# Delta-rule and attention mixer followed by a top-4 expert layer

A Trainium2 kernel in raw Bass, and a series of changes to it. Each change is traced through the code, then its result is given.

The kernel takes 256 tokens through a conditioned norm, a chunked gated delta-rule path and a causal softmax attention path, mixes the two, and then applies a 32-expert top-4 feed-forward layer. The sync queue streams weights through a ring of slots, six in the mixer and sixteen for the experts, and each slot has its own `landed` semaphore and is refilled only after its use has been counted. The tensor engine works in eight PSUM banks, the scalar engine runs table functions and copies, the vector engine runs elementwise work and routing, and gpsimd issues small loads. Hand-written semaphores order the engines, and `settle()` makes the vector engine wait for its own chained instructions. The expert part loops over `J` jobs of 64 slots, where `gather()` selects tokens by matmul from a three-part bf16 split held in `hb`.

## The inputs

The reference program's inputs, by name, type and shape:

~~~text
x: float32 [1, 256, 1024]
c: float32 [1, 1024]
w_ada: float32 [1, 1024, 6144]
b_ada: float32 [1, 6144]
g_pre_mix: float32 [1, 1024]
g_post_mix: float32 [1, 1024]
g_pre_ffn: float32 [1, 1024]
g_post_ffn: float32 [1, 1024]
w_in: float32 [1, 1024, 5640]
conv_w: float32 [1, 4, 1536]
a_log: float32 [1, 4]
dt_bias: float32 [1, 4]
g_dn_out: float32 [1, 128]
w_br_a: float32 [1, 512, 1024]
w_br_b: float32 [1, 512, 1024]
w_o: float32 [1, 1024, 1024]
w_router: float32 [1, 1024, 32]
b_router: float32 [1, 32]
w_gu: float32 [1, 32, 1024, 2048]
b_gu: float32 [1, 32, 2048]
w_down: float32 [1, 32, 1024, 1024]
b_down: float32 [1, 32, 1024]
~~~

## The kernel

This version passes the check below. Parts that the changes do not touch are left out, as marked.

~~~python
import numpy as np
import concourse.bass as bass
from concourse import mybir
from contextlib import ExitStack
F32 = mybir.dt.float32
BF16 = mybir.dt.bfloat16
I32 = mybir.dt.int32
ALU = mybir.AluOpType
ACT = mybir.ActivationFunctionType
AX = mybir.AxisListType
P = 128
D = 1024
S = 256
NT = S // P
KD = D // P
HD = 128
H = 4
W = H * HD
CHUNK = 64
TAPS = 4
HALF_ROPE = HD // 8
NE = 32
TOPK = 4
F = 1024
KF = F // P
SLOTS = 64
MAXJ = NE + S * TOPK // SLOTS
JC = MAXJ + 1
EPS = 1e-6
LIMIT = 7.0
ALPHA = 1.702
NEG = -1e30
BLK = 256
UNIT = KD * BLK
GU_UNITS = KD
DN_UNITS = KF // 2
UPE = GU_UNITS + DN_UNITS
RING = 16
ROW_BANK = (6, 7, 0, 1)
BIAS_BANK = (2, 4, 5, 6)
GROUP = 4
LAPS = GROUP * UPE // RING
OWN = 12
MIX_RING = 6
CONST = {}
_at = 0
# ... lines 47 to 52 left out
NCONST = _at
def shape_constants():
    c = np.zeros((P, NCONST), np.float32)
    def put(name, value):
        a, n = CONST[name]
        c[:value.shape[0], a:a + n] = value
# ... lines 59 to 88 left out
def build(nc, A, out):
    ctx = ExitStack()
    with ctx:
        def sb(name, shape, dt=F32):
            return ctx.enter_context(nc.sbuf_tensor(name, shape, dt))
        def sem(name):
            return ctx.enter_context(nc.semaphore(name))
        B = [ctx.enter_context(nc.psum_tensor(f"bank{i}", [P, 512], F32)) for i in range(8)]
# ... lines 97 to 111 left out
        def const(name):
            a, n = CONST[name]
            return cst[:, a:a + n]
# ... lines 115 to 125 left out
        def scratch(at, n):
            return ring[:, scr + at:scr + at + n]
        TW = H * HD
# ... lines 129 to 135 left out
        def tile(buf, t):
            return buf[:, t * TW:(t + 1) * TW]
        def head(buf, t, h):
            return buf[:, t * TW + h * HD:t * TW + (h + 1) * HD]
        def small(a, n):
            return sm[:, a:a + n]
# ... lines 142 to 168 left out
        bdn = mbx[:, 2 * D:3 * D]
        lv = const("level")
        posj = lv[:, 0:2 * NT * JC]
        sgat = lv[:, 256:256 + NT * SLOTS // 2].bitcast(BF16)
        GF, GM, SH2, G2 = (mod[:, i * D:(i + 1) * D] for i in range(4))
        gpm, gpf, gqf = (mbx[:, i * D:(i + 1) * D] for i in range(3))
        names = """const_in x_in small_in wba_in x2_in rows_in modb_in bdn_in silu_c zeros sq_x ss_x ssx_e rt_x col_ps h_ok
            unit_used proj conv ract a_read sq_k ss_ps ss_e rtn qk_n ba_ps ba_sb bat_ps ax axe g_ok cum_ps
            cum_a cum_v tr_ps ktok gcb_ps dt_v dt_a egb_a bb_ps kk_ps lt_v qk_v l_ps t1_v a_ps m_v x_ps tt_v
            uw_ps uw_a ws_ps vn_v o_ps o_a st_ps s_v ro_a ro_v ot_ps oa_v rope_v sc_ps mx_v p_a pn_v pt_ps
            pt_a ob_ps ob_a mod_a mod_v ya_ps ya_v mix_ps mix_a mix_q xss hss hb0 xsr x1 h2 hb1 h2t_ps h2t lg_ps lg_v ex_a
            sel_v pos_ps pos_v cnt_v jt_ps oh_v job_ps tab_v y0_ps y0_v zero_b selg gat xg_a gu_a gu_v
            trn g_rdy sg_rdy act_v ctr c_a y_a sc accd fss fsr fo out_d vch ach scratch_dead bgu_in
# ... lines 182 to 188 left out
        USE = {name: i for i, name in enumerate(plan)}
        IN_COLS = {"q": 0, "k": 512, "v": 1024, "z": 1536, "mq": 2056, "mk": 2568, "mv": 3080, "g": 3592}
# ... lines 191 to 204 left out
        NU = len(units)
        assert NU % MIX_RING == 0
        ROUNDS = NU // MIX_RING
        def reader(name):
            kind = name[:-1]
            if kind in ("q", "k", "v"):
                return "conv"
            return {"M": "mod_a", "s": "mx_v", "t": "pt_a", "o": "ob_a"}.get(kind, "a_read")
        def read_count(use):
            return sum(reader(n) == reader(plan[use]) for n in plan[:use + 1])
        def slot(i):
            if i < OWN:
                return ring[:, i * UNIT:(i + 1) * UNIT]
            return (hT[:, :], rows[:, :], mod[:, D:3 * D], mod[:, 3 * D:5 * D])[i - OWN]
        def landed_count(g):
            return 16 * (g // RING + 1) + (16 * ROUNDS if g % RING < MIX_RING else 0)
        def unit_source(i):
            kind, c = units[i]
            if kind in ("bra", "brb"):
                return A["w_br_a" if kind == "bra" else "w_br_b"][:, c:c + 512].rearrange("(k p) n -> p k n", p=P)
            w = A[{"ada": "w_ada", "in": "w_in", "o": "w_o"}[kind]]
            return w[:, c:c + BLK].rearrange("(k p) n -> p k n", p=P)
        block = ctx.enter_context(nc.Block())
        @block.sync
        def _(sp):
            for i in range(NU):
                if i >= MIX_RING:
                    sp.wait_ge(s["unit_used"], i - MIX_RING + 1)
                v = slot(i % MIX_RING).rearrange("p (k n) -> p k n", k=4 if units[i][0][:2] == "br" else KD)
                sp.dma_start(v, unit_source(i)).then_inc(landed[i % MIX_RING], 16)
                if i == 0:
                    sp.dma_start(wba[:, :].rearrange("p (k n) -> p k n", k=KD),
                                 A["w_in"][:, 2048:2056].rearrange("(k p) n -> p k n", p=P)).then_inc(s["wba_in"], 16)
            def load(e, g):
                u, dst = g % UPE, slot(g % RING)
                if u < GU_UNITS:
                    src = A["w_gu"][bass.ds(e, 1), u * P:(u + 1) * P, :].rearrange("e p n -> p (e n)")
                else:
                    v = u - GU_UNITS
                    src = A["w_down"][bass.ds(e, 1), v * 2 * P:(v + 1) * 2 * P, :].rearrange("e (f p) n -> p (e f) n", p=P)
                    dst = dst.rearrange("p (f n) -> p f n", f=2)
                sp.dma_start(dst, src).then_inc(landed[g % RING], 16)
            def group(e0, g0):
                last = None
                for g in range(g0, GROUP * UPE):
                    before = g - RING
                    de, u = before // UPE, before % UPE
                    if de != last:
                        jobs = sp.value_load(table[0:1, bass.ds(e0 + (de + 1), 1)], min_val=1, max_val=MAXJ)
                        last = de
                    sp.wait_ge(used[u], jobs)
                    load(e0 + g // UPE, g)
            for g in range(RING):
                if g < MIX_RING:
                    sp.wait_ge(s["unit_used"], NU - MIX_RING + g + 1)
                elif g == MIX_RING:
                    sp.wait_ge(s["scratch_dead"], 1)
                elif g == OWN:
                    sp.wait_ge(s["lg_ps"], NT)
                elif g == OWN + 1:
                    sp.wait_ge(s["x1"], NT)
                elif g == OWN + 2:
                    sp.wait_ge(s["h2"], 4)
                load(g // UPE, g)
            sp.wait_ge(s["tab_v"], 1)
            group(0, RING)
            with sp.Fori(1, NE // GROUP) as n:
                group(n * GROUP, 0)
            for t in range(NT):
                sp.wait_ge(s["fo"], t + 1)
                sp.dma_start(out[t * P:(t + 1) * P, :], xs[:, t * D:(t + 1) * D]).then_inc(s["out_d"], 16)
            sp.wait_ge(s["out_d"], 16 * NT)
        @block.gpsimd
        def _(pool):
            pool.memset(silc, 0.0).then_inc(s["zeros"], 1)
            pool.wait_ge(s["proj"], 4)
            pool.dma_start(cst[:, 2 * P:], A["cst"][:, 2 * P:]).then_inc(s["const2_in"], 16)
            for i, c in enumerate((2048, 3072, 4096, 5120)):
                pool.dma_start(mod[:, (i + 1) % 4 * D:((i + 1) % 4 + 1) * D], A["b_ada"][0:1, c:c + D].partition_broadcast(P)).then_inc(s["modb_in"], 16)
            for t in range(NT):
                pool.dma_start(xs[:, t * D:(t + 1) * D], A["x"][t * P:(t + 1) * P, :]).then_inc(s["x2_in"], 16)
            pool.dma_start(rbr, A["b_router"][0:1, :].partition_broadcast(P)).then_inc(s["x2_in"], 16)
            pool.dma_start(wrt[:, :].rearrange("p (k n) -> p k n", k=KD),
                           A["w_router"].rearrange("(k p) n -> p k n", p=P)).then_inc(s["x2_in"], 16)
            pool.wait_ge(s["ob_a"], H)
            for i, n in enumerate(("g_post_mix", "g_pre_ffn", "g_post_ffn")):
                pool.dma_start(mbx[:, i * D:(i + 1) * D], A[n][0:1, :].partition_broadcast(P)).then_inc(s["rows_in"], 16)
            pool.wait_ge(s["mod_v"], 4)
            pool.memset(mbx[:, 2 * D:3 * D], 0.0).then_inc(s["zero_b"], 1)
            pool.wait_ge(s["zero_b"], 1)
            pool.dma_start(bdn[0:NE, :], A["b_down"]).then_inc(s["bdn_in"], 16)
            pool.dma_start(bgu, A["b_gu"]).then_inc(s["bgu_in"], 16)
        def bank(kind, n):
            return B[USE[f"{kind}{n}"] % 2][:, :]
        def turns(name):
            return sum(n[:-1] not in ("s", "t", "o") for n in plan[:USE[name] + 1])
        @block.scalar
        def _(act):
            def turn_done(kind, n):
                act.wait_ge(s["proj"], turns(f"{kind}{n}"))
            act.dma_start(hTk, A["xT"].rearrange("(k p) t -> p k t", p=P)).then_inc(s["x_in"], 16)
            act.dma_start(col[:, 0:81], A["columns"]).then_inc(s["small_in"], 16)
            act.dma_start(cst[:, 0:2 * P], A["cst"][:, 0:2 * P]).then_inc(s["const_in"], 16)
            act.dma_start(alog, A["a_log"][0:1, :].partition_broadcast(P)).then_inc(s["small_in"], 16)
            act.dma_start(dtb, A["dt_bias"][0:1, :].partition_broadcast(P)).then_inc(s["small_in"], 16)
            act.wait_ge(s["small_in"], 16 * 3)
            act.wait_ge(s["zeros"], 1)
            act.activation(silc.rearrange("p (k n) -> p k n", n=32)[:, :, 0], ccol, ACT.Silu).then_inc(s["silu_c"], 1)
            act.wait_ge(s["x_in"], 16)
            act.activation(rows[:, :], hT[:, :], ACT.Square).then_inc(s["sq_x"], 1)
            act.wait_ge(s["ssx_e"], 1)
            act.activation(rmsb, rmsb, ACT.Sqrt).then_inc(s["rt_x"], 1)
            act.activation(alog, alog, ACT.Exp).then_inc(s["ach"], 1)
            act.wait_ge(s["ss_x"], 1)
            for q in range(4):
                turn_done("c", q)
                act.activation(rows[:, q * 512:(q + 1) * 512], bank("c", q), ACT.Copy).then_inc(s["a_read"], 1)
            def silu_conv(n):
                dst = (kT, kT, qT, qT, vT, vT)[n][:, (n % 2) * 512:(n % 2) * 512 + 512]
                act.wait_ge(s["conv"], n + 1)
                act.activation(dst, dst, ACT.Silu).then_inc(s["ract"], 1)
            def square_norm(which):
                src = kT if which == 0 else qT
                if which == 1:
                    act.wait_ge(s["ss_ps"], 1)
                act.wait_ge(s["ract"], 2 * which + 2)
                act.activation(squares[:, 0:1024], src, ACT.Square).then_inc(s["sq_k"], 1)
            def root_norm(which):
                r = rnorm[:, which * 1024:(which + 1) * 1024]
                act.wait_ge(s["ss_e"], which + 1)
                act.activation(r, r, ACT.Sqrt).then_inc(s["rtn"], 1)
# ... lines 336 to 360 left out
            def decay_exp(t):
                act.wait_ge(s["dt_v"], t + 1)
                if t == 0:
                    act.wait_ge(s["ss_ps"], 2)
                act.activation(tile(egb, t), B[6][:, :], ACT.Exp).then_inc(s["egb_a"], 1)
                act.activation(tile(DT, t), tile(DT, t), ACT.Exp).then_inc(s["dt_a"], 1)
# ... lines 367 to 380 left out
            def copy_rotary(n):
                kind = ("mq", "mk")[n // 2]
                turn_done(kind, n % 2)
                dst = (mq, mk)[n // 2][:, (n % 2) * 512:(n % 2) * 512 + 512]
                act.activation(dst, bank(kind, n % 2), ACT.Copy).then_inc(s["a_read"], 1)
            def copy_v(n):
                turn_done("mv", n)
                for t in range(NT):
                    ins = act.activation(mv[:, t * TW + n * BLK:t * TW + (n + 1) * BLK],
                                         bank("mv", n)[:, t * BLK:(t + 1) * BLK], ACT.Copy)
                ins.then_inc(s["a_read"], 1)
            def gate_sig(n):
                turn_done("g", n)
                act.activation(gv[n // 4][:, (n % 4) * 512:(n % 4) * 512 + 512], bank("g", n),
                               ACT.Sigmoid).then_inc(s["a_read"], 1)
# ... lines 396 to 400 left out
            def mod_row(q):
                if q >= 4:
                    turn_done("M", q - 3 if q % 2 == 0 else q - 4)
                turn_done("r", q)
                act.activation(rows[:, (q % 4) * 512:(q % 4) * 512 + 512], bank("r", q), ACT.Copy).then_inc(s["a_read"], 1)
            act.wait_ge(s["col_ps"], 1)
            after = {name: i for i, name in enumerate(plan)}
            for name in sorted(["r0", "r1", "mv0", "r2", "r3", "mv1", "r4", "g0", "r5", "g1", "r6", "r7", "g2"], key=after.get):
# ... lines 409 to 414 left out
            def softmax_exp(h):
                p = prob[:, (h % 2) * 768:(h % 2) * 768 + 384]
                act.wait_ge(s["mx_v"], h + 1)
                act.activation(p[:, 0:128], p[:, 0:128], ACT.Exp, bias=mstat[:, 0:1], scale=HD ** -0.5, accum_out=mstat[:, 2:3]).then_inc(s["p_a"], 1)
                act.activation(p[:, 128:384], p[:, 128:384], ACT.Exp, bias=mstat[:, 1:2], scale=HD ** -0.5, accum_out=mstat[:, 3:4]).then_inc(s["p_a"], 1)
            def softmax_copies(h):
                pt = prob[:, (h % 2) * 768 + 384:(h % 2) * 768 + 768]
                act.wait_ge(s["pt_ps"], h + 1)
                act.activation(pt, bank("t", h)[:, 0:384], ACT.Copy).then_inc(s["pt_a"], 1)
                act.wait_ge(s["ob_ps"], h + 1)
                act.activation(obT[:, h * S:(h + 1) * S], bank("o", h)[:, 0:S], ACT.Copy).then_inc(s["ob_a"], 1)
            def out_copy(n):
                t, r0 = n // 2, CHUNK * (n % 2)
                act.wait_ge(s["o_ps"], n + 1)
                act.activation(tile(otok, t)[r0:r0 + CHUNK, :], B[2 + t][r0:r0 + CHUNK, :], ACT.Copy).then_inc(s["o_a"], 1)
# ... lines 430 to 439 left out
            for n in range(4):
# ... lines 441 to 445 left out
                if n == 0:
                    act.wait_ge(s["ya_v"], KD)
                for t in range(NT):
                    ins = act.activation(gv[1][:, (NT * n + t) * BLK:(NT * n + t + 1) * BLK], B[n % 2][:, t * BLK:(t + 1) * BLK],
                                         ACT.Square, accum_out=ssum[:, 4 * t + n:4 * t + n + 1])
                ins.then_inc(s["mix_q"], 1)
            act.wait_ge(s["xsr"], 1)
            act.activation(rsc[:, 0:2], ssum[:, 10:12], ACT.Sqrt).then_inc(s["xss"], 1)
            for t in range(NT):
                act.wait_ge(s["x1"], t + 1)
                act.activation(hT[:, t * D:(t + 1) * D], xs[:, t * D:(t + 1) * D], ACT.Square,
                               accum_out=ssum[:, 12 + t:13 + t]).then_inc(s["hss"], 1)
                act.wait_ge(s["xsr"], t + 2)
                act.activation(rsc[:, 4 + t:5 + t], ssum[:, 14 + t:15 + t], ACT.Sqrt).then_inc(s["hss"], 1)
            for t in range(NT):
                a = slice(t * D, (t + 1) * D)
                if t == 0:
                    act.wait_ge(s["h2"], 2)
                    act.activation(hb[:, 0, t, :], gv[0][:, a], ACT.Copy).then_inc(s["hb0"], 1)
                for q in range(2):
                    act.wait_ge(s["h2t_ps"], 2 * t + q + 1)
                    act.wait_ge(s["hss"], 4)
                    act.activation(hTk[:, 4 * q:4 * q + 4, t * P:(t + 1) * P],
                                   B[2 * t + q][:, :].rearrange("p (k x) -> p k x", k=4), ACT.Copy).then_inc(s["h2t"], 1)
                if t == 1:
                    act.activation(hb[:, 0, t, :], gv[0][:, a], ACT.Copy).then_inc(s["hb0"], 1)
            act.wait_ge(s["lg_v"], 1)
            for t in range(NT):
                act.activation(rt[:, 64 + t * NE:64 + (t + 1) * NE], rt[:, t * NE:(t + 1) * NE], ACT.Exp,
                               bias=mx[:, 8 * t + 1:8 * t + 2]).then_inc(s["ex_a"], 1)
            act.wait_ge(s["gat"], 1)
            act.activation(xg, B[3][:, :], ACT.Copy).then_inc(s["xg_a"], 1)
            act.wait_ge(s["tab_v"], 1)
            J = act.value_load(table[0:1, NE:NE + 1], min_val=NE, max_val=MAXJ)
# ... lines 480 to 483 left out
            with act.Fori(0, J) as j:
                act.wait_ge(used[GU_UNITS - 1], j + 1)
                act.activation(gus[:, 0:512], B[0][:, :], ACT.Copy).then_inc(s["gu_a"], 1)
                act.wait_ge(s["gat"], j + 2)
                act.activation(xg, B[3][:, :], ACT.Copy).then_inc(s["xg_a"], 1)
                for q in range(2):
                    act.wait_ge(s["g_rdy"], 2 * j + q + 1)
# ... lines 491 to 502 left out
        def _(dve):
            v = nc.vector
            done = [0]
            def chain(ins):
                done[0] += 1
                ins.then_inc(s["vch"], 1)
            def settle():
                dve.wait_ge(s["vch"], done[0])
            def heads4(ap):
                return ap.rearrange("p (h d) -> p h d", h=H)
            def over_heads(ap):
                return ap.rearrange("p (a d) -> p a d", a=1).broadcast_to([P, H, ap.shape[1]])
            def root_arg(dst, src, scale, eps):
                return v.tensor_scalar(dst, src, scale, eps, ALU.mult, ALU.add)
            dve.wait_ge(s["ss_x"], 1)
            root_arg(rmsb, B[7][:, 0:S], 1.0 / D, EPS).then_inc(s["ssx_e"], 1)
            dve.wait_ge(s["rt_x"], 1)
            chain(v.reciprocal(rmsb, rmsb))
            settle()
            chain(v.tensor_tensor(hTk, hTk, rmsb.rearrange("p (a t) -> p a t", a=1).broadcast_to([P, KD, S]), ALU.mult))
            dve.wait_ge(s["col_ps"], 1)
            dve.wait_ge(s["small_in"], 16 * 3)
            chain(v.tensor_tensor(shG, B[6][:, 0:16], bcol, ALU.add))
            settle()
            chain(v.scalar_tensor_tensor(out=shG[:, 8:16], in0=shG[:, 8:16], scalar=1.0, in1=gcol, op0=ALU.add, op1=ALU.mult))
            settle()
            for k in range(KD):
                v.tensor_scalar(hTk[:, k, :], hTk[:, k, :], shG[:, 8 + k:9 + k], shG[:, k:k + 1], ALU.mult, ALU.add).then_inc(s["h_ok"], 1)
            def conv(n):
                base = (kT, kT, qT, qT, vT, vT)[n]
                first = (4, 6, 0, 2, 8, 10)[n]
                name = ("k0", "k1", "q0", "q1", "v0", "v1")[n]
                dve.wait_ge(s["proj"], turns(name))
                for j in range(TAPS):
                    if j:
# ... lines 538 to 550 left out
            def norm_arg(which):
                dve.wait_ge(s["ss_ps"], which + 1)
                for i in range(2):
                    ins = v.tensor_scalar(rnorm[:, which * 1024 + i * 512:which * 1024 + (i + 1) * 512],
                                          B[2 + 2 * which + i][:, :], 1e-6, None, ALU.add)
                    if i == 0:
                        chain(ins)
                ins.then_inc(s["ss_e"], 1)
            def normalise(which):
                r = rnorm[:, which * 1024:(which + 1) * 1024]
                dve.wait_ge(s["rtn"], which + 1)
                chain(v.reciprocal(r, r))
                settle()
                if which == 0:
                    v.tensor_tensor(kT, kT, r, ALU.mult).then_inc(s["qk_n"], 1)
                else:
                    v.scalar_tensor_tensor(out=qT, in0=qT, scalar=HD ** -0.5, in1=r, op0=ALU.mult, op1=ALU.mult).then_inc(s["qk_n"], 1)
# ... lines 568 to 602 left out
            def decay_arg(t):
                dve.wait_ge(s["gcb_ps"], t + 1)
                for h in range(H):
                    ins = v.scalar_tensor_tensor(out=head(DT, t, h), in0=B[6][:, h * HD:(h + 1) * HD], scalar=gc[:, t * H + h:t * H + h + 1],
                                                 in1=const("decaymask"), op0=ALU.subtract, op1=ALU.add)
                    if h < H - 1:
                        chain(ins)
                ins.then_inc(s["dt_v"], 1)
# ... lines 611 to 626 left out
            def level(l):
                a = const("level")[:, l * P:(l + 1) * P]
                return over_heads(a)
            for t in range(NT):
# ... lines 631 to 636 left out
                v.tensor_tensor(heads4(tile(TT, t)), heads4(tile(TT, t)), over_heads(ident), ALU.add).then_inc(s["t1_v"], 1)
            dve.wait_ge(s["a_read"], read_count(USE["mk1"]))
            swap = [(i + HALF_ROPE) % (2 * HALF_ROPE) for i in range(2 * HALF_ROPE)]
            for i, m in enumerate((mq, mk)):
                R = 2 * HALF_ROPE
# ... lines 642 to 653 left out
            def mod_sum(i):
                dve.wait_ge(s["proj"], turns(f"M{i}"))
                dve.wait_ge(s["modb_in"], 64)
                row = (i // 2 + 1) % 4 * D + i % 2 * 512
                v.tensor_tensor(mod[:, row:row + 512], mod[:, row:row + 512], bank("M", i), ALU.add).then_inc(s["mod_a"], 1)
            dve.wait_ge(s["const2_in"], 16)
            for l in range(1, 6):
# ... lines 661 to 676 left out
            for n in range(4):
# ... lines 678 to 689 left out
                if n:
                    dve.wait_ge(s["pn_v"], 2 * n)
                if n >= 2:
                    dve.wait_ge(s["pt_ps"], n - 1)
                chain(v.tensor_tensor(p[:, 0:128], bank("s", n)[:, 0:128], const("causal"), ALU.add))
                chain(v.tensor_copy(p[:, 128:256], bank("s", n)[:, 128:256]))
                chain(v.tensor_tensor(p[:, 256:384], bank("s", n)[:, 256:384], const("causal"), ALU.add))
                settle()
                chain(v.tensor_reduce(mstat[:, 0:1], p[:, 0:128], AX.X, ALU.max))
                chain(v.tensor_reduce(mstat[:, 1:2], p[:, 128:384], AX.X, ALU.max))
                settle()
                v.tensor_scalar(mstat[:, 0:2], mstat[:, 0:2], -HD ** -0.5, None, ALU.mult).then_inc(s["mx_v"], 1)
                if n < 3:
                    dve.wait_ge(s["st_ps"], n + 1)
                    if n == 0:
                        v.tensor_copy(state, B[7][:, :]).then_inc(s["s_v"], 1)
                    else:
                        for h in range(H):
                            c = hf * 8 + t * H + h
                            st = state[:, h * HD:(h + 1) * HD]
                            ins = v.scalar_tensor_tensor(out=st, in0=st, scalar=dec[:, c:c + 1], in1=B[7][:, h * HD:(h + 1) * HD],
                                                         op0=ALU.mult, op1=ALU.add)
                            if h < H - 1:
                                chain(ins)
                        ins.then_inc(s["s_v"], 1)
                    dve.wait_ge(s["s_v"], n + 1)
                dve.wait_ge(s["p_a"], 2 * n + 2)
                chain(v.reciprocal(mstat[:, 4:6], mstat[:, 2:4]))
                settle()
                v.tensor_scalar(p[:, 0:128], p[:, 0:128], mstat[:, 4:5], None, ALU.mult).then_inc(s["pn_v"], 1)
                v.tensor_scalar(p[:, 128:384], p[:, 128:384], mstat[:, 5:6], None, ALU.mult).then_inc(s["pn_v"], 1)
            for t in range(NT):
                dve.wait_ge(s["ro_a"], t + 1)
                chain(v.tensor_reduce(ssum[:, t * H:(t + 1) * H], heads4(tile(qd, t)), AX.X, ALU.add))
            settle()
            root_arg(ssum[:, 0:8], ssum[:, 0:8], 1.0 / HD, EPS).then_inc(s["ro_v"], 1)
            dve.wait_ge(s["ro_a"], 3)
            chain(v.reciprocal(rsc[:, 0:8], rsc[:, 0:8]))
            settle()
            for t in range(NT):
                for h in range(H):
                    v.tensor_scalar(head(otok, t, h), head(otok, t, h), rsc[:, t * H + h:t * H + h + 1], None, ALU.mult).then_inc(s["ro_v"], 1)
            for t in range(NT):
                dve.wait_ge(s["ot_ps"], t + 1)
                v.scalar_tensor_tensor(out=heads4(oaT)[:, :, t * P:(t + 1) * P], in0=heads4(B[4 + t][:, :]), scalar=gdn,
                                       in1=heads4(zT)[:, :, t * P:(t + 1) * P], op0=ALU.mult, op1=ALU.mult).then_inc(s["oa_v"], 1)
            dve.wait_ge(s["rows_in"], 48)
            dve.wait_ge(s["mod_a"], 8)
            v.tensor_tensor(GM, GM, gpm, ALU.mult).then_inc(s["mod_v"], 1)
            v.scalar_tensor_tensor(out=G2, in0=G2, scalar=1.0, in1=gpf, op0=ALU.add, op1=ALU.mult).then_inc(s["mod_v"], 1)
            v.tensor_tensor(GF, GF, gqf, ALU.mult).then_inc(s["mod_v"], 2)
            for j in range(KD):
                b = B[2 + j % 2]
                ga, gb = (gv[i][:, j * S:(j + 1) * S] for i in range(2))
                dve.wait_ge(s["ya_ps"], j + 1)
                if j == 0:
                    dve.wait_ge(s["a_read"], read_count(USE["g7"]))
                chain(v.tensor_tensor(ga, ga, b[:, 0:S], ALU.mult))
                chain(v.tensor_tensor(gb, gb, b[:, S:2 * S], ALU.mult))
                settle()
                v.tensor_tensor(hTk[:, j, :], ga, gb, ALU.add).then_inc(s["ya_v"], 1)
            dve.wait_ge(s["mod_v"], 4)
            for n in range(4):
                dve.wait_ge(s["mix_a"], n + 1)
                for t in range(NT):
                    a = slice(t * D + n * BLK, t * D + (n + 1) * BLK)
                    chain(v.tensor_tensor(gv[0][:, a], rows[:, a], GM[:, n * BLK:(n + 1) * BLK], ALU.mult))
            dve.wait_ge(s["mix_q"], 4)
            chain(v.tensor_reduce(ssum[:, 8:10], ssum[:, 0:8].rearrange("p (t n) -> p t n", t=NT), AX.X, ALU.add))
            settle()
# ... lines 760 to 762 left out
            settle()
            dve.wait_ge(s["x2_in"], 64)
            for t in range(NT):
                a = slice(t * D, (t + 1) * D)
                v.scalar_tensor_tensor(out=xs[:, a], in0=gv[0][:, a], scalar=rsc[:, 2 + t:3 + t], in1=xs[:, a], op0=ALU.mult, op1=ALU.add).then_inc(s["x1"], 1)
            for t in range(NT):
                a = slice(t * D, (t + 1) * D)
                dve.wait_ge(s["x1"], t + 1)
                chain(v.tensor_tensor(gv[1][:, a], xs[:, a], G2, ALU.mult))
                dve.wait_ge(s["hss"], 2 * t + 1)
                root_arg(ssum[:, 14 + t:15 + t], ssum[:, 12 + t:13 + t], 1.0 / D, EPS).then_inc(s["xsr"], 1)
                dve.wait_ge(s["hss"], 2 * t + 2)
                chain(v.reciprocal(rsc[:, 6 + t:7 + t], rsc[:, 4 + t:5 + t]))
                settle()
                for q in range(2):
                    a = slice(t * D + q * 512, t * D + (q + 1) * 512)
                    v.scalar_tensor_tensor(out=gv[0][:, a], in0=gv[1][:, a], scalar=rsc[:, 6 + t:7 + t], in1=SH2[:, q * 512:(q + 1) * 512],
                                           op0=ALU.mult, op1=ALU.add).then_inc(s["h2"], 1)
            def rest_1(t):
                a = slice(t * D, (t + 1) * D)
                dve.wait_ge(s["hb0"], t + 1)
                dve.wait_ge(s["h2"], 2 * t + 2)
                chain(v.tensor_tensor(gv[1][:, a], gv[0][:, a], hb[:, 0, t, :], ALU.subtract))
            def part_2(t):
                settle()
                chain(v.tensor_copy(hb[:, 1, t, :], gv[1][:, t * D:(t + 1) * D]))
            def part_3(t):
                settle()
                v.tensor_tensor(hb[:, 2, t, :], gv[1][:, t * D:(t + 1) * D], hb[:, 1, t, :], ALU.subtract).then_inc(s["hb1"], 1)
# ... lines 792 to 831 left out
            settle()
            chain(v.reciprocal(misc[:, 2:4], misc[:, 2:4]))
            settle()
            for t in range(NT):
                e = slice(t * NE, (t + 1) * NE)
                chain(v.tensor_scalar(wts[:, e], ex[:, e], misc[:, 2 + t:3 + t], None, ALU.mult))
            rest_1(1)
            dve.wait_ge(s["pos_ps"], 1)
            chain(v.scalar_tensor_tensor(out=posm, in0=B[5][:, 0:2 * NE], scalar=1.0, in1=selt, op0=ALU.add, op1=ALU.mult))
            nrow, jend, ncol = misc[:, 32:64], misc[:, 64:96], misc[0:NE, 8:9]
            chain(v.tensor_scalar(nrow, B[5][:, 64:64 + NE], float(SLOTS), 1.0, ALU.is_gt, ALU.add))
            chain(v.tensor_scalar(ncol, B[5][0:NE, 96:97], float(SLOTS), 1.0, ALU.is_gt, ALU.add))
            settle()
            chain(v.tensor_scalar(posm, posm, -1.0, None, ALU.add))
            for m in range(2, S // SLOTS):
                chain(v.scalar_tensor_tensor(out=nrow, in0=B[5][:, 64:64 + NE], scalar=float(SLOTS * m), in1=nrow, op0=ALU.is_gt, op1=ALU.add))
                chain(v.scalar_tensor_tensor(out=ncol, in0=B[5][0:NE, 96:97], scalar=float(SLOTS * m), in1=ncol, op0=ALU.is_gt, op1=ALU.add))
                settle()
            v.tensor_copy(misc[0:1, 16:17], ones[0:1, 0:1]).then_inc(s["pos_v"], 1)
            chain(v.memset(ffn[:, S:2 * S], 0.0))
            chain(v.tensor_tensor_scan(jend, ones[:, 0:NE], nrow, 0.0, ALU.mult, ALU.add))
            settle()
            chain(v.tensor_tensor(nrow, jend, nrow, ALU.subtract))
            settle()
            chain(v.tensor_copy(table[0:1, 0:NE], nrow[0:1, :]))
            v.tensor_copy(table[0:1, NE:NE + 1], jend[0:1, NE - 1:NE]).then_inc(s["tab_v"], 1)
            jst, jen, jst64 = misc[0:NE, 9:10], misc[0:NE, 10:11], misc[0:NE, 11:12]
            pqw = ffn[0:NE, 0:512]
            oh, oh1 = ffn[0:NE, 512:512 + JC], ffn[0:NE, 576:576 + JC]
            part_2(1)
            dve.wait_ge(s["jt_ps"], 1)
            settle()
            chain(v.tensor_copy(misc[0:NE, 9:11], B[7][0:NE, 0:2]))
            settle()
            chain(v.tensor_scalar(jst64, jst, float(SLOTS), None, ALU.mult))
            chain(v.tensor_scalar(oh1, const("iota")[0:NE, :], jst, None, ALU.is_ge))
# ... lines 868 to 879 left out
            def gather_select(j):
                for t in range(NT):
                    ins = v.tensor_scalar(sgat[:, t * SLOTS:(t + 1) * SLOTS], slot_row, posj[:, bass.ds(j + t * JC, 1)], None, ALU.is_equal)
                    if t == 0:
                        chain(ins)
                ins.then_inc(s["selg"], 1)
# ... lines 886 to 891 left out
            chain(v.memset(swt, 0.0))
            chain(v.memset(ysb, 0.0))
            v.memset(cab, 0.0).then_inc(s["cnt_v"], 1)
            dve.wait_ge(s["y0_ps"], 1)
            dve.wait_ge(s["h2t_ps"], 4)
            for i in range(4):
                v.tensor_copy(acc[:, i * 512:(i + 1) * 512], B[BIAS_BANK[i]][:, :]).then_inc(s["y0_v"], 1)
            dve.wait_ge(s["tab_v"], 1)
            J = dve.value_load(table[0:1, NE:NE + 1], min_val=NE, max_val=MAXJ)
            dve.wait_ge(s["bgu_in"], 16)
            settle()
            before_loop = done[0]
            PER = 12
            with dve.Fori(0, J) as j:
                done[0] = 0
                def settle_j():
                    dve.wait_ge(s["vch"], j * PER + (before_loop + done[0]))
                def chain_j(ins):
                    done[0] += 1
                    ins.then_inc(s["vch"], 1)
# ... lines 912 to 928 left out
                for q in range(2):
# ... lines 930 to 937 left out
                    settle_j()
                    v.tensor_scalar(gq, gq, LIMIT, None, ALU.min).then_inc(s["g_rdy"], 1)
                    chain_j(v.tensor_scalar(uq, uq, LIMIT, -LIMIT, ALU.min, ALU.max))
                    settle_j()
# ... lines 942 to 959 left out
            dve.wait_ge(s["fss"], 3)
            v.reciprocal(rsc[:, 10:12], rsc[:, 8:10]).then_inc(s["fsr"], 1)
            dve.wait_ge(s["fsr"], 2)
            for t in range(NT):
                a = slice(t * D, (t + 1) * D)
                v.scalar_tensor_tensor(out=gv[1][:, a], in0=acc[:, a], scalar=rsc[:, 10 + t:11 + t], in1=GF, op0=ALU.mult, op1=ALU.mult).then_inc(s["fsr"], 1)
                dve.wait_ge(s["fsr"], 3 + t)
                v.tensor_tensor(xs[:, a], xs[:, a], gv[1][:, a], ALU.add).then_inc(s["fo"], 1)
        @block.tensor
        def _(pe):
            def sum8(out_ap, lhs, rhs):
                for k in range(KD):
                    ins = pe.matmul(out_ap, lhs(k), rhs(k), start=(k == 0), stop=(k == KD - 1))
                return ins
            def free_bank(use):
                if use >= 2:
                    pe.wait_ge(s[reader(plan[use - 2])], read_count(use - 2))
            def unit(i, k=KD):
                pe.wait_ge(landed[i % MIX_RING], 16 * (i // MIX_RING + 1))
                return slot(i % MIX_RING).rearrange("p (k n) -> p k n", k=k)
            pe.wait_ge(s["const_in"], 16)
            pe.wait_ge(s["sq_x"], 1)
            sum8(B[7][:, 0:S], lambda k: ones, lambda k: rows[:, k * S:(k + 1) * S]).then_inc(s["ss_x"], 1)
            sil3 = silc.rearrange("p (k n) -> p k n", n=32)
            def finish_turn(ins, name):
                ins.then_inc(s["proj"], 1)
                pe.wait_ge(s["proj"], turns(name))
                pe.sem_inc(s["unit_used"], 1)
# ... lines 988 to 999 left out
            def shift_scale_columns(q):
                pe.wait_ge(s["a_read"], q + 1)
                for j in range(4 * q, 4 * q + 4):
                    ins = pe.matmul(B[6][:, j:j + 1], rows[:, j * P:(j + 1) * P], ones[:, 0:1], start=True, stop=True)
                if q == 3:
                    ins.then_inc(s["col_ps"], 1)
# ... lines 1006 to 1015 left out
            def project(name):
                use = USE[name]
                free_bank(use)
                w = unit(UNIT_OF[name])
                for c in range(2):
                    ins = sum8(B[use % 2][:, c * S:(c + 1) * S], lambda k: w[:, k, c * P:(c + 1) * P], lambda k: hTk[:, k, :])
                finish_turn(ins, name)
            def project_v(name):
                use = USE[name]
                free_bank(use)
                w = unit(UNIT_OF[name])
                for t in range(NT):
                    ins = sum8(B[use % 2][:, t * BLK:(t + 1) * BLK], lambda k: hTk[:, k, t * P:(t + 1) * P], lambda k: w[:, k, :])
                finish_turn(ins, name)
            def mod_half(i):
                use = USE[f"M{i}"]
                free_bank(use)
                r = i // 2 * 2
                pe.wait_ge(s["a_read"], read_count(USE[f"r{r + i % 2}"]))
                a = (i % 4) * 512
                pe.matmul(B[use % 2][:, :], ones, rows[:, a:a + 512], start=True, stop=True).then_inc(s["proj"], 1)
            def norm_sums(which):
                pe.wait_ge(s["sq_k"], which + 1)
                for h in range(H):
                    ins = pe.matmul(B[2 + 2 * which + h // 2][:, (h % 2) * S:(h % 2) * S + S], ones, squares[:, h * S:(h + 1) * S],
                                    start=True, stop=True)
                ins.then_inc(s["ss_ps"], 1)
# ... lines 1043 to 1059 left out
            def token_layout(src, t, bank):
                for h in range(H):
                    ins = pe.transpose(bank[:, h * HD:(h + 1) * HD], src[:, h * S + t * P:h * S + (t + 1) * P], ident)
                ins.then_inc(s["tr_ps"], 1)
# ... lines 1064 to 1090 left out
            def products(t):
                if t == 0:
                    pe.wait_ge(s["ktok"], 2 * NT * H)
                    pe.wait_ge(s["ktv"], NT * H)
                    pe.wait_ge(s["qk_n"], 2)
                for i, x in enumerate((kT, qT)):
                    for h in range(H):
                        a = slice(h * S + t * P, h * S + (t + 1) * P)
                        ins = pe.matmul(B[2 + 2 * i + t][:, h * HD:(h + 1) * HD], kT[:, a], x[:, a], start=True, stop=True)
                ins.then_inc(s["kk_ps"], 1)
# ... lines 1101 to 1113 left out
            def double_a(l, t):
                pe.wait_ge(s["t1_v"], 2 * NT) if l == 1 else pe.wait_ge(s["tt_v"], (l - 2) * NT + t + 1)
                for h in range(H):
                    ins = pe.matmul(B[2 + t][:, h * HD:(h + 1) * HD], head(LT, t, h), head(T, t, h), start=True, stop=True)
                ins.then_inc(s["a_ps"], 1)
# ... lines 1119 to 1210 left out
            for j in range(KD):
# ... lines 1212 to 1219 left out
                if j % 4 == 3:
                    pe.wait_ge(s["ya_ps"], j + 1)
                    pe.sem_inc(s["unit_used"], 2)
            pe.wait_ge(s["ya_v"], KD)
            for n in range(4):
                w = unit(O0 + n)
                if n >= 2:
                    pe.wait_ge(s["mix_q"], n - 1)
                for t in range(NT):
                    ins = sum8(B[n % 2][:, t * BLK:(t + 1) * BLK], lambda k: hTk[:, k, t * P:(t + 1) * P], lambda k: w[:, k, :])
                ins.then_inc(s["mix_ps"], 1)
                pe.wait_ge(s["mix_ps"], n + 1)
                pe.sem_inc(s["unit_used"], 1)
            pe.wait_ge(s["mix_q"], 4)
            pe.wait_ge(s["x2_in"], 64)
            w3 = wrt[:, :].rearrange("p (k n) -> p k n", k=KD)
            for t in range(NT):
# ... lines 1237 to 1266 left out
            for i in range(4):
                pe.matmul(B[7][:, 128 + i * JC:128 + (i + 1) * JC], pqw[:, i * P:(i + 1) * P], oh, start=True, stop=True)
            pe.matmul(B[7][0:1, 128 + 4 * JC:128 + 5 * JC], const("expert")[0:NE, :], oh, start=True, stop=True).then_inc(s["job_ps"], 1)
            pe.wait_ge(s["bdn_in"], 16)
            def bias_rows(t):
                for n in range(2):
                    ins = pe.matmul(B[BIAS_BANK[2 * t + n]][:, :], ffn[:, S + t * P:S + (t + 1) * P], bdn[:, n * 512:(n + 1) * 512], start=True, stop=True)
                return ins
            def gather():
                for c in range(KD):
                    for i in range(3):
                        for t in range(NT):
                            ins = pe.matmul(B[3][:, c * SLOTS:(c + 1) * SLOTS], hb[:, i, t, c * P:(c + 1) * P],
                                            sgat[:, t * SLOTS:(t + 1) * SLOTS], start=(i == 0 and t == 0), stop=(i == 2 and t == 1))
                ins.then_inc(s["gat"], 1)
            bias_rows(0)
            pe.wait_ge(s["hb1"], 2)
            pe.wait_ge(s["selg"], 1)
            gather()
            bias_rows(1).then_inc(s["y0_ps"], 1)
            pe.wait_ge(s["cnt_v"], 1)
            pe.wait_ge(s["tab_v"], 1)
            def weights(group, r, u):
                g = r * UPE + u
                pe.wait_ge(landed[g % RING], group * (16 * LAPS) + landed_count(g))
                return slot(g % RING)
            def job(j, group, r):
                pe.wait_ge(s["xg_a"], j + 1)
                pe.wait_ge(s["gu_a"], j + 1)
                pe.wait_ge(s["gu_v"], j + 1)
# ... lines 1297 to 1321 left out
                pe.wait_ge(s["selw"], j + 1)
                pe.wait_ge(s["xg_a"], j + 2)
                for t in range(NT):
                    for half in range(2):
# ... lines 1326 to 1349 left out
            J = pe.value_load(table[0:1, NE:NE + 1], min_val=NE, max_val=MAXJ)
# ... lines 1351 to 1355 left out
def kernel(**inputs):
    import concourse.bacc as bacc
    from concourse.bass_utils import run_bass_kernel_spmd
    def arr(n):
        return np.asarray(inputs[n])
    def columns(v, n):
        return np.ascontiguousarray(v.reshape(n, P).T)
# ... lines 1363 to 1379 left out
    for n, a in data.items():
        a = np.ascontiguousarray(a)
        arrays[f"in_{n}"] = a
        A[n] = nc.dram_tensor(f"in_{n}", a.shape, mybir.dt.from_np(a.dtype), kind="ExternalInput").ap()
    out = nc.dram_tensor("out_0", (S, D), F32, kind="ExternalOutput").ap()
# ... lines 1385 to 1388 left out
~~~

## The check

Each version is built for the chip and then run in the instruction-level simulator with its race detector on. The run must end, and the outputs must be finite and agree with the reference within bounds. A version can fail by a data race (a PSUM bank conflict among them), a semaphore race, a deadlock, NaN or inf, wrong values, a read of memory that it has not written, or a refusal by the build. The simulator fills memory that was never written with NaN and refuses most reads of bytes that still belong to an earlier tile.

## Change 1, to the kernel above

~~~diff
--- before.py
+++ after.py
@@ -37,7 +37,6 @@
 UPE = GU_UNITS + DN_UNITS
 RING = 16
 ROW_BANK = (6, 7, 0, 1)
-BIAS_BANK = (2, 4, 5, 6)
 GROUP = 4
 LAPS = GROUP * UPE // RING
 OWN = 12
@@ -895,7 +894,7 @@
             dve.wait_ge(s["y0_ps"], 1)
             dve.wait_ge(s["h2t_ps"], 4)
             for i in range(4):
-                v.tensor_copy(acc[:, i * 512:(i + 1) * 512], B[BIAS_BANK[i]][:, :]).then_inc(s["y0_v"], 1)
+                v.tensor_copy(acc[:, i * 512:(i + 1) * 512], B[2 + i][:, :]).then_inc(s["y0_v"], 1)
             dve.wait_ge(s["tab_v"], 1)
             J = dve.value_load(table[0:1, NE:NE + 1], min_val=NE, max_val=MAXJ)
             dve.wait_ge(s["bgu_in"], 16)
@@ -1270,7 +1269,7 @@
             pe.wait_ge(s["bdn_in"], 16)
             def bias_rows(t):
                 for n in range(2):
-                    ins = pe.matmul(B[BIAS_BANK[2 * t + n]][:, :], ffn[:, S + t * P:S + (t + 1) * P], bdn[:, n * 512:(n + 1) * 512], start=True, stop=True)
+                    ins = pe.matmul(B[2 + 2 * t + n][:, :], ffn[:, S + t * P:S + (t + 1) * P], bdn[:, n * 512:(n + 1) * 512], start=True, stop=True)
                 return ins
             def gather():
                 for c in range(KD):
~~~

The change removes `BIAS_BANK` and places the four output blocks of `bias_rows` in `B[2]` to `B[5]`, from which the vector engine copies them to `acc`. Two things are to be checked: whether `B[3]` holds its `bias_rows(0)` block when the copy to `acc` reads it, and whether the vector engine's reads of the counts in `B[5]` are complete before `bias_rows(1)` writes that bank.

`bias_rows(0)` now fills `B[2]` and `B[3]`, and `gather()` follows on the tensor engine. With 8 values of `c` and 64 columns each, `gather()` writes all 512 columns of `B[3]` and raises `gat`. The scalar engine then reads that bank in `act.activation(xg, B[3][:, :], ACT.Copy)` behind `act.wait_ge(s["gat"], 1)`. The vector engine's copy for `i` = 1 also reads `B[3]`, behind `y0_ps` at 1 and `h2t_ps` at 4.

The scalar copy raises only `xg_a`, which neither wait counts, so nothing orders the two reads of bank 3. The Trainium skill's PSUM page counts read against read on one bank and quadrant as a collision, and both reads cover 128 partitions. The bank also holds gathered tokens instead of bias rows, but that wrong value shows only when outputs are compared.

The reads of `B[5]` are chained and settled before any call of `gather_select` raises `selg`, and `bias_rows(1)` stands behind `pe.wait_ge(s["selg"], 1)`. That bank is safe; the unordered pair on `B[3]` is a data race.

Verdict: it fails with a data race.

Result: the version failed with a data race.

~~~text
PsumBankConflict: PSUM bank conflict (core 0): DVE READ(bank3) and the earlier Activation READ(bank3) both use PSUM bank 3, partitions 0-31, and nothing orders them: the earlier instruction is Activation instruction #133 and engine DVE is only synchronized with Activation instructions through #132. Two engines may not access one 2048-byte PSUM bank within the same 32-partition quadrant at the same time, reads included and whether or not their bytes overlap (here partitions 0-127 on Activation and 0-127 on DVE): the bank is one single-ported RAM per partition and the hardware does not arbitrate. On trn2 the NEFF runs to completion and NRT reports TRAINIUM_NC_ERROR_TYPE_PSUM_COLLISION (NRT_EXEC_COMPLETED_WITH_ERR, code 1004), a colliding read can return corrupted data and a colliding Activation or DVE write is mostly dropped; measured for every pairing of a PE write, an Activation read or write and a DVE read or write in one block, clean across quadrants and across banks. Order the two with a semaphore wait, or put them on different banks. (neuron-cc's scheduler fences such pairs, in a pass concourse does not run; Tile serializes the accesses to each PSUM bank.)
[cut]
~~~

## Change 2, to the kernel above

~~~diff
--- before.py
+++ after.py
@@ -835,7 +835,6 @@
             for t in range(NT):
                 e = slice(t * NE, (t + 1) * NE)
                 chain(v.tensor_scalar(wts[:, e], ex[:, e], misc[:, 2 + t:3 + t], None, ALU.mult))
-            rest_1(1)
             dve.wait_ge(s["pos_ps"], 1)
             chain(v.scalar_tensor_tensor(out=posm, in0=B[5][:, 0:2 * NE], scalar=1.0, in1=selt, op0=ALU.add, op1=ALU.mult))
             nrow, jend, ncol = misc[:, 32:64], misc[:, 64:96], misc[0:NE, 8:9]
@@ -848,7 +847,6 @@
                 chain(v.scalar_tensor_tensor(out=ncol, in0=B[5][0:NE, 96:97], scalar=float(SLOTS * m), in1=ncol, op0=ALU.is_gt, op1=ALU.add))
                 settle()
             v.tensor_copy(misc[0:1, 16:17], ones[0:1, 0:1]).then_inc(s["pos_v"], 1)
-            chain(v.memset(ffn[:, S:2 * S], 0.0))
             chain(v.tensor_tensor_scan(jend, ones[:, 0:NE], nrow, 0.0, ALU.mult, ALU.add))
             settle()
             chain(v.tensor_tensor(nrow, jend, nrow, ALU.subtract))
@@ -858,7 +856,6 @@
             jst, jen, jst64 = misc[0:NE, 9:10], misc[0:NE, 10:11], misc[0:NE, 11:12]
             pqw = ffn[0:NE, 0:512]
             oh, oh1 = ffn[0:NE, 512:512 + JC], ffn[0:NE, 576:576 + JC]
-            part_2(1)
             dve.wait_ge(s["jt_ps"], 1)
             settle()
             chain(v.tensor_copy(misc[0:NE, 9:11], B[7][0:NE, 0:2]))
~~~

The change deletes the calls `rest_1(1)` and `part_2(1)` and the memset of `ffn[:, S:2 * S]` from the vector engine's routing code. Two things are to be checked: whether every element of `ffn[:, S:2 * S]` that `bias_rows` reads is written and finite, and whether `gv[1]` and `hb[:, 1, 1, :]` hold the second token tile's remainder and its bf16 part when they are read.

`bias_rows` reads columns 256 to 511 of `ffn` on 128 partitions. Rows 0 to 31 belong to `pqw = ffn[0:NE, 0:512]`; the memset zeroed rows 32 to 127 as well. The matching rows of `bdn` are zero, because gpsimd clears `mbx[:, 2 * D:3 * D]` before loading 32 rows, so finite leftovers there add nothing. The second place decides without this region.

`part_2` writes `hb[:, 1, t, :]`, and its call for `t` = 1 is gone. `pe.wait_ge(s["hb1"], 2)` needs one count from each of two `part_3` calls, so `part_3(1)` still subtracts `hb[:, 1, 1, :]`, 1024 bf16 elements on each of 128 partitions. Bytes never written are NaN in the simulator. Bytes of an earlier fp32 use, read as bf16, are NaN wherever a low half has all exponent bits set and a nonzero fraction.

Without `rest_1(1)`, `gv[1]` also keeps `xs` times `G2` for that tile, a wrong but finite value that only the final comparison sees. The nonfinite operand is met earlier, in `part_3(1)`.

Verdict: it produces NaN or inf.

Result: the version produced NaN or inf.

~~~text
NonfiniteError: qkv has 254 nan elements, 0.19378662109375%
~~~

## Change 3, to the kernel above

~~~diff
--- before.py
+++ after.py
@@ -37,7 +37,6 @@
 UPE = GU_UNITS + DN_UNITS
 RING = 16
 ROW_BANK = (6, 7, 0, 1)
-BIAS_BANK = (2, 4, 5, 6)
 GROUP = 4
 LAPS = GROUP * UPE // RING
 OWN = 12
@@ -464,7 +463,6 @@
                     act.activation(hb[:, 0, t, :], gv[0][:, a], ACT.Copy).then_inc(s["hb0"], 1)
                 for q in range(2):
                     act.wait_ge(s["h2t_ps"], 2 * t + q + 1)
-                    act.wait_ge(s["hss"], 4)
                     act.activation(hTk[:, 4 * q:4 * q + 4, t * P:(t + 1) * P],
                                    B[2 * t + q][:, :].rearrange("p (k x) -> p k x", k=4), ACT.Copy).then_inc(s["h2t"], 1)
                 if t == 1:
@@ -768,6 +766,7 @@
             for t in range(NT):
                 a = slice(t * D, (t + 1) * D)
                 dve.wait_ge(s["x1"], t + 1)
+                dve.wait_ge(s["mix_q"], 4)
                 chain(v.tensor_tensor(gv[1][:, a], xs[:, a], G2, ALU.mult))
                 dve.wait_ge(s["hss"], 2 * t + 1)
                 root_arg(ssum[:, 14 + t:15 + t], ssum[:, 12 + t:13 + t], 1.0 / D, EPS).then_inc(s["xsr"], 1)
@@ -895,7 +894,7 @@
             dve.wait_ge(s["y0_ps"], 1)
             dve.wait_ge(s["h2t_ps"], 4)
             for i in range(4):
-                v.tensor_copy(acc[:, i * 512:(i + 1) * 512], B[BIAS_BANK[i]][:, :]).then_inc(s["y0_v"], 1)
+                v.tensor_copy(acc[:, i * 512:(i + 1) * 512], B[2 + i][:, :]).then_inc(s["y0_v"], 1)
             dve.wait_ge(s["tab_v"], 1)
             J = dve.value_load(table[0:1, NE:NE + 1], min_val=NE, max_val=MAXJ)
             dve.wait_ge(s["bgu_in"], 16)
@@ -1270,7 +1269,7 @@
             pe.wait_ge(s["bdn_in"], 16)
             def bias_rows(t):
                 for n in range(2):
-                    ins = pe.matmul(B[BIAS_BANK[2 * t + n]][:, :], ffn[:, S + t * P:S + (t + 1) * P], bdn[:, n * 512:(n + 1) * 512], start=True, stop=True)
+                    ins = pe.matmul(B[2 + 2 * t + n][:, :], ffn[:, S + t * P:S + (t + 1) * P], bdn[:, n * 512:(n + 1) * 512], start=True, stop=True)
                 return ins
             def gather():
                 for c in range(KD):
@@ -1279,11 +1278,12 @@
                             ins = pe.matmul(B[3][:, c * SLOTS:(c + 1) * SLOTS], hb[:, i, t, c * P:(c + 1) * P],
                                             sgat[:, t * SLOTS:(t + 1) * SLOTS], start=(i == 0 and t == 0), stop=(i == 2 and t == 1))
                 ins.then_inc(s["gat"], 1)
-            bias_rows(0)
+            bias_rows(1)
             pe.wait_ge(s["hb1"], 2)
             pe.wait_ge(s["selg"], 1)
             gather()
-            bias_rows(1).then_inc(s["y0_ps"], 1)
+            pe.wait_ge(s["xg_a"], 1)
+            bias_rows(0).then_inc(s["y0_ps"], 1)
             pe.wait_ge(s["cnt_v"], 1)
             pe.wait_ge(s["tab_v"], 1)
             def weights(group, r, u):
~~~

The change moves the bias rows to `B[2]` through `B[5]`, runs `bias_rows(1)` before `gather()` and `bias_rows(0)` after an `xg_a` wait, drops an `hss` wait and adds a `mix_q` wait. Two things are to be checked: whether the `Square` writes to `hT` finish before the copies into `hTk`, and whether `B[3]` keeps each result until its reader has finished.

The `Square` for `t` = 0 raises `hss` to 1, its `Sqrt` to 2, and the `Square` for `t` = 1 to 3. The vector engine passes `dve.wait_ge(s["hss"], 2 * t + 1)` at 3 before the `root_arg` that takes `xsr` to 3. The scalar engine needs that 3 at `act.wait_ge(s["xsr"], t + 2)` before its second `Sqrt`, and the copies into `hTk` follow that in its program. Both `Square` writes are complete by then. The added `mix_q` wait asks for 4, already met above it.

`bias_rows(1)` writes `B[4]` and `B[5]`, so `gather()` has `B[3]` alone. It now stands ahead of the `selg` wait, but still behind the job matmuls that read `oh`. The vector engine writes `oh` after the `settle()` behind `jt_ps`, which covers its reads of the counts in `B[5]`, and those matmuls have to be ordered behind that write in a kernel that passes the race detector. `pe.wait_ge(s["xg_a"], 1)` holds `bias_rows(0)` until the scalar copy has read `B[3]`; that copy needs `gat`, not `y0_ps`, so no circle forms. `y0_ps` then releases the vector copies of `B[2]` to `B[5]`.

A later `gather()` needs a new `sgat`. `JC = MAXJ + 1` lets the selection into `sgat` run one job ahead inside the vector loop, behind the four copies in a queue the Trainium skill's PSUM page calls strict FIFO. `B[3]` keeps the bias block until it is read.

Verdict: it passes the check.

Result: the version passed the check.

## Change 4, to the kernel above

~~~diff
--- before.py
+++ after.py
@@ -464,7 +464,6 @@
                     act.activation(hb[:, 0, t, :], gv[0][:, a], ACT.Copy).then_inc(s["hb0"], 1)
                 for q in range(2):
                     act.wait_ge(s["h2t_ps"], 2 * t + q + 1)
-                    act.wait_ge(s["hss"], 4)
                     act.activation(hTk[:, 4 * q:4 * q + 4, t * P:(t + 1) * P],
                                    B[2 * t + q][:, :].rearrange("p (k x) -> p k x", k=4), ACT.Copy).then_inc(s["h2t"], 1)
                 if t == 1:
~~~

The change deletes the scalar engine's wait on `hss` ahead of the copies from `B[2 * t + q]` into `hTk`. Two things are to be checked: whether the output-projection matmuls have finished reading `hTk` before those copies write it, and whether the `Square` writes to both halves of `hT` are complete, by an order the remaining semaphores establish, before the copies write the same bytes.

The output projection reads `hTk` in four groups, one per `n`. The scalar `Square` for each `n` reads that group's product in `B[n % 2]` and raises `mix_q`. Its fourth count lets the vector engine past `dve.wait_ge(s["mix_q"], 4)` to raise `x1` and then `h2`, and the first copy stands behind `act.wait_ge(s["h2"], 2)`. The Trainium skill's TensorE page has matmuls complete in program order, so every read of `hTk` is over. The deleted wait counted scalar instructions, and this order does not need it.

Copies with `q` = 1 write `k` 4 to 7, inside columns 1024 to 2047 of `hT`, already for `t` = 0, so the copies for that tile need both `Square` writes complete. Those writes raise `hss` to 1 and 3, with a `Sqrt` making 2. The vector engine waits for 1 and 3 before the `root_arg` calls that take `xsr` to 2 and 3. The scalar engine waits for `xsr` at 2 before the first of these two `Sqrt` instructions and at 3 before the second, ahead of all copies into `hTk` in its program.

The fourth `hss` count belongs to the second `Sqrt`, which writes `rsc[:, 5:6]` and not `hT`. Both halves are ordered without the wait.

Verdict: it passes the check.

Result: the version passed the check.
